# A change to a kernel

A Trainium2 kernel in Tile. Each change is traced through the code before it is run; then its result is given, and at the end why.

## The inputs

From the reference program:

~~~python
D_MODEL = 2048
BATCH = 1
SEQ = 256
DEPTH = 1
HEAD_DIM = 128
N_HEADS_A = 6
N_HEADS_B = 6
N_HEADS_C = 4
W_A = N_HEADS_A * HEAD_DIM
W_B = N_HEADS_B * HEAD_DIM
W_C = N_HEADS_C * HEAD_DIM
Q_RANK_A = 512
KV_RANK_A = 256
N_IDX_HEADS = 16
IDX_DIM = 64
TOPK_A_MAX = 256
MOBA_BLOCK = 256
MOBA_TOPK = 3
N_MEM = 256
N_ALIBI = N_HEADS_A + N_HEADS_B
N_GROUPS = 4
EXPERTS_PER_GROUP = 8
N_EXPERTS = N_GROUPS * EXPERTS_PER_GROUP
TOPK_IN_GROUP = 2
D_EXPERT = 512
Q_BLOCK = 128
ALPHA = (2 * DEPTH) ** 0.25
BETA = (8 * DEPTH) ** -0.25
NORM_EPS = 1e-5
NEG = -1e30
kernel_name = 'hybrid_dsa_moba_mem_hmoe_deepnorm'
~~~

The reference program's inputs, by name, type and shape:

~~~text
x: float32 [1, 256, 2048]
mem: float32 [1, 256, 2048]
w_mem_kv: float32 [2048, 1024]
w_in: float32 [1, 2048, 3664]
g_cq: float32 [1, 512]
g_ckv: float32 [1, 256]
g_kidx: float32 [1, 64]
b_kidx: float32 [1, 64]
w_uq: float32 [1, 512, 768]
w_uqi: float32 [1, 512, 1024]
w_ukv: float32 [1, 256, 1536]
w_up_a: float32 [1, 768, 2048]
w_up_b: float32 [1, 768, 2048]
w_up_c: float32 [1, 512, 2048]
w_gate: float32 [1, 2048, 6144]
b_gate: float32 [1, 6144]
w_o: float32 [1, 2048, 2048]
ln1_g: float32 [1, 2048]
ln1_b: float32 [1, 2048]
w_grp: float32 [1, 2048, 4]
b_grp: float32 [1, 4]
w_rt: float32 [1, 2048, 32]
b_rt: float32 [1, 32]
w1: float32 [1, 32, 2048, 512]
w3: float32 [1, 32, 2048, 512]
w2: float32 [1, 32, 512, 2048]
ln2_g: float32 [1, 2048]
ln2_b: float32 [1, 2048]
~~~

## The kernel

This version passes the check below. Parts that the changes do not touch are left out, as marked.

~~~python
from contextlib import ExitStack
import concourse.bass as bass
import concourse.tile as tile
from concourse import mybir
from concourse.masks import make_identity
from concourse._compat import with_exitstack
F32 = mybir.dt.float32
F32R = mybir.dt.float32r
BF16 = mybir.dt.bfloat16
I32 = mybir.dt.int32
U32 = mybir.dt.uint32
AF = mybir.ActivationFunctionType
ALU = mybir.AluOpType
AX = mybir.AxisListType
PSUM = bass.MemoryType.PSUM
P = 128
D = 2048
T = 256
NKT = D // P
HD = 128
HA, HB, HC = 6, 6, 4
NIH, IDIM = 16, 64
NM = 256
TOPK = T // 4
NG, EPG = 4, 8
NE = NG * EPG
DE = 512
SLOT = 32
NQ = NE // 4
ALPHA = 2.0 ** 0.25
EPS = 1e-5
BIG = 1e30
ISC = HD ** -0.5
SLOPES = [2.0 ** (-8.0 * i / (HA + HB)) for i in range(1, HA + HB + 1)]
W2D = 2 * D
NSK = 3
HALVES = 9, 11, 15
NW, NL = 36, 40
PRE = 2 * (NSK + 1)
WOL = (3, 9, 14, 20, 25, 31, 37, 43, 48, 53)
XL = (1, 5, 12, 18, 22)
KW = (6, 6, 6, 10, 4, 12)
SP, LATE = 3, 3
@with_exitstack
def hybrid_trunk(ctx: ExitStack, tc: tile.TileContext, xp, xT, memT, w_mem_kv, w_in, gq, gkv, g_kidx, b_kidx,
# ... lines 46 to 48 left out
    cst = ctx.enter_context(tc.tile_pool(name="cst", bufs=1))
    keep = ctx.enter_context(tc.tile_pool(name="keep", bufs=1))
    ident = cst.tile([P, P], F32, name="ident")
    make_identity(nc, ident)
    io = cst.tile([P, SLOT + 1], F32, name="io")
    nc.gpsimd.iota(io, pattern=[[1, SLOT + 1]], base=0, channel_multiplier=0, allow_small_or_imprecise_dtypes=True)
    io32, io1 = io[:, :SLOT], io[:, 1:]
    tri = cst.tile([P, P], BF16, name="tri")
    ones = cst.tile([P, P], BF16, name="ones")
    nc.vector.memset(ones, 1.0)
    nhalf = cst.tile([P, 1], F32, name="nhalf")
    nc.vector.memset(nhalf, -0.5)
    wb = ctx.enter_context(tc.tile_pool(name="wb", bufs=1))
    stt = wb.tile([P, 6 * 512], F32, name="stt")
    ph1 = ExitStack()
    cs1 = ph1.enter_context(tc.tile_pool(name="cs1", bufs=1, side="right"))
    gq_s = cs1.tile([P, 4], F32, name="gq_s")
    gkv_s = cs1.tile([P, 2], F32, name="gkv_s")
    bgd = ctx.enter_context(tc.tile_pool(name="drm", bufs=1, space=bass.MemoryType.DRAM)).tile([48, P], F32, name="bgd")
    g1p = cst.tile([P, NKT], F32, name="g1p")
    b1p = cst.tile([P, NKT], F32, name="b1p")
    g1n = cst.tile([P, NKT], F32, name="g1n")
    b1n = cst.tile([P, NKT], F32, name="b1n")
    wgr = cs1.tile([P, NKT, NW], F32, name="wgr")
    gw_s, bw_s = (cst.tile([P, NW], F32, name=n) for n in ("gw_s", "bw_s"))
    red = cs1.tile([P, 2, NW], F32, name="red")
    onf = cs1.tile([P, 1], F32, name="onf")
    def load_consts():
# ... lines 77 to 81 left out
        def turn():
            tp = pa.tile([P, 512], F32, name="bgt", tag="pa")
            nc.tensor.transpose(tp[:48, :P], bg_s, ident)
            nc.scalar.copy(bg_t, tp[:48, :P])
            nc.sync.dma_start(bgd, bg_t)
        later.append((20, turn))
# ... lines 88 to 92 left out
    def rsqrt_eps(pool, dst, src, scale, tag):
        t = pool.tile([P, 1], F32, name=f"re_{tag}", tag="re")
        nc.vector.tensor_scalar(t, src, scale, EPS, ALU.mult, ALU.add)
        nc.gpsimd.tensor_tensor(dst, t, nhalf, ALU.pow)
    wsp = ph1.enter_context(tc.tile_pool(name="wsp", bufs=3, side="right"))
    xms = [ExitStack(), ExitStack()]
    xmb, xma = (x.enter_context(tc.tile_pool(name=n, bufs=2, side="right")) for x, n in zip(xms[::-1], ("xmb", "xma")))
    k2 = ctx.enter_context(tc.tile_pool(name="k2", bufs=1))
    slots = [k2.tile([P, W2D], F32, name=f"wk{i}") for i in range(NSK)]
    mos = ExitStack()
    g8 = mos.enter_context(tc.tile_pool(name="g8", bufs=6))
    mo = mos.enter_context(tc.tile_pool(name="mo", bufs=4))
    wks = ExitStack()
    wk = wks.enter_context(tc.tile_pool(name="wk", bufs=2))
    ps1 = ExitStack()
    pj = ps1.enter_context(tc.tile_pool(name="pj", bufs=4, space=PSUM))
    pa = ps1.enter_context(tc.tile_pool(name="pa", bufs=3, space=PSUM))
    class Ring:
        def __init__(self, t, o, n, w):
            self.v, self.i = [t[:, o + k * w:o + (k + 1) * w] for k in range(n)], -1
        def __call__(self):
            self.i += 1
            return self.v[self.i % len(self.v)]
# ... lines 116 to 122 left out
        def __init__(self, H, L, per):
            self.Ht, self.Lt, self.per = H, L, per
        def H(self, kt, a=0, b=T):
            return self.Ht[kt // self.per][:, kt % self.per, a:b]
        def L(self, kt, a=0, b=T):
            return self.Lt[kt // self.per][:, kt % self.per, a:b]
    def split(h, l, src):
        nc.scalar.copy(h, src)
        nc.vector.tensor_tensor(l, src, h.bitcast(F32), ALU.subtract)
    def act_tiles(pool, nm):
        ts = [q.tile([P, 8, T], F32R, name=f"{nm}{n}", tag="a") for q, n in zip(pool, ("H0", "L0", "H1", "L1"))]
        return Act(ts[0::2], ts[1::2], 8)
    stg = Ring(stt, 0, 6, 512)
    def load_part(a, src, kt, n, nm, st=None):
        if st is None:
            st = stg()[:, :n * T].rearrange("p (k t) -> p k t", t=T)
        nc.sync.dma_start(st, src[:, kt:kt + n, :])
        o = kt % 8
        split(a.Ht[kt // 8][:, o:o + n, :], a.Lt[kt // 8][:, o:o + n, :], st)
    units = []
    R = {}
    def proj(src, c0, n, act, nkt, kind, evac, last=False, k0=0):
        state = {}
        kp = 2 if n == 256 else 1
        nu = nkt // kp
        for u in range(nu):
            def ld(u=u):
                st = state["s", u] = stg()
                R["ld"] = nc.sync.dma_start(st[:, :kp * n].rearrange("p (k n) -> p k n", k=kp),
                                  src[(k0 + u * kp) * P:(k0 + (u + 1) * kp) * P, c0:c0 + n].rearrange("(k p) n -> p k n", p=P))
            def sp(u=u):
                wh, wl = (wsp.tile([P, 512], F32R, name=t, tag=t) for t in ("wh", "wl"))
                split(wh[:, :kp * n], wl[:, :kp * n], state.pop(("s", u))[:, :kp * n])
                state[u] = (wh, wl)
            def mm(u=u, cs=(0, 1)):
                if u == 0:
                    state["ps"] = [pj.tile([P, 512], F32, name=f"ps{h}", tag="ps") for h in range(2 if kind == "S" or n > 256 else 1)]
                ps = state["ps"]
                a = act()
                for k in range(kp):
                    wh, wl = (t[:, k * n:(k + 1) * n] for t in state[u])
                    kt = k0 + u * kp + k
                    st_, sp_ = kt == k0, kt == k0 + nkt - 1
                    if kind == "W":
                        for b in range(n // P):
                            o = ps[b // 2][:, b % 2 * T:b % 2 * T + T]
                            hb, lb = wh[:, b * P:(b + 1) * P], wl[:, b * P:(b + 1) * P]
                            nc.tensor.matmul(o, hb, a.H(kt), start=st_ and b % 2 == 0, stop=False,
                                             skip_group_check=True)
                            nc.tensor.matmul(o, hb, a.L(kt), start=False, stop=False, skip_group_check=True)
                            nc.tensor.matmul(o, lb, a.H(kt), start=False, stop=sp_, skip_group_check=True)
                    else:
# ... lines 175 to 180 left out
            def run(u=u):
                mm(u, (0,) if last and u >= nu - 3 else (0, 1))
                if u < nu - 1:
                    return
                if not last:
                    return evac(state["ps"])
                evac(state["ps"], (0,))
                mm(u - 2, (1,))
                mm(u - 1, (1,))
                logit_step(len(WO) - 1, 0)
                mm(u, (1,))
                R["fin"] = state["ps"][1]
            units.append((ld, sp, run))
    def proj_cols(src, c0, ncols, act, nkt, kind, evac):
        for o in range(0, ncols, 512):
            n = min(512, ncols - o)
            proj(src, c0 + o, n, act, nkt, kind, lambda ps, o=o, n=n: evac(ps, o, n))
    A = {}
    A["x"] = act_tiles((xma, xma, xmb, xmb), "x")
    xst = [mo.tile([P, 8, T], F32, name=f"xst{i}", tag="a") for i in range(2)]
    X = lambda: A["x"]
    cqL = g8.tile([P, 8, T], F32R, name="cqL", tag="g")
    ckL = g8.tile([P, 8, T], F32R, name="ckL", tag="g")
# ... lines 204 to 206 left out
    wi = wk.tile([P, 2, NIH], F32, name="wi", bufs=1)
    bgb = wk.tile([P, 512], F32, name="bgb", bufs=1)
    bg_s = wk.tile([P, 48], F32, name="bg_s", bufs=1)
    bg_t = wk.tile([48, P], F32, name="bg_t", bufs=1)
    later = []
    def latent(ps, c, n, a, gs, nm):
        sq = t512()
        ss = wk.tile([P, 1], F32, name=f"ss_{nm}", tag="ss")
        nc.scalar.activation(sq[:, :n], ps, AF.Square, accum_out=ss)
        rs = wk.tile([P, 1], F32, name=f"rs_{nm}", tag="rs")
# ... lines 217 to 219 left out
        def rest():
            tp = pa.tile([P, 4, P], F32, name=f"tp_{nm}", tag="pa")
            kn = n // P
            for k in range(kn):
                nc.tensor.transpose(tp[:, k, :], cn[:, k * P:(k + 1) * P], ident)
            cg = t512().rearrange("p (k t) -> p k t", t=P)
            nc.vector.tensor_tensor(cg[:, :kn], tp[:, :kn], gs.unsqueeze(2).to_broadcast([P, kn, P]), ALU.mult)
            split(a.Ht[0][:, 0:kn, c * P:(c + 1) * P], a.Lt[0][:, 0:kn, c * P:(c + 1) * P], cg[:, :kn])
        later.append((10, rest))
    def ev_cq(ps):
        for c in range(2):
            latent(ps[c], c, 512, A["cq"], gq_s, f"cq{c}")
    def ev_ckv(ps):
        for c in range(2):
            st = wk.tile([P, 6], F32, name=f"kst{c}", tag="kst")
            mv = wk.tile([P, 2], F32, name=f"kmv{c}", tag="kmv")
            nc.vector.bn_stats(st, ps[c][:, 256:320])
            nc.vector.bn_aggr(mv, st)
            rs = wk.tile([P, 1], F32, name=f"krs{c}", tag="rs")
# ... lines 239 to 245 left out
            def rest(c=c, kc=kc):
                tp = pa.tile([P, 512], F32, name=f"ktp{c}", tag="pa")
                nc.tensor.transpose(tp[:, :P], kc.rearrange("p a b -> p (a b)"), ident)
                nc.scalar.copy(kiT[:, c * P:(c + 1) * P], tp[:, :P])
            later.append((10, rest))
            latent(ps[c][:, :256], c, 256, A["ckv"], gkv_s, f"kv{c}")
    proj(w_in, 0, 512, X, NKT, "S", ev_cq)
    proj(w_in, 512, 336, X, NKT, "S", ev_ckv)
    mkv = g8.tile([P, 8, T], F32, name="mkv", tag="g")
    mk = mkv[:, 0:4]
    mv_ = mkv[:, 4:8].rearrange("p (c a) b -> p c (a b)", c=2)
    def blk_evac(dst, scale=None):
        def ev(ps, o, n):
            for b in range(0, n // P, 2):
                d = dst(o // P + b)
                s = ps[b // 2].rearrange("p (k t) -> p k t", k=2)
                if (b // 2) % 2 == 0:
                    nc.scalar.mul(d, s, 1.0 if scale is None else scale)
                else:
                    nc.vector.tensor_scalar(d, s, 1.0 if scale is None else scale, None, ALU.mult)
        return ev
    def tok_evac(dst):
        def ev(ps, o, n):
            nc.scalar.copy(dst[:, 0, o:o + n], ps[0][:, :n])
            nc.vector.tensor_copy(dst[:, 1, o:o + n], ps[1][:, :n])
        return ev
    qct = g8.tile([P, 8, T], F32, name="qct", tag="g")
    proj_cols(w_in, 3152, 512, X, NKT, "W", blk_evac(lambda b: qct[:, b:b + 2], ISC))
    M = lambda: A["m"]
    proj(w_mem_kv, 0, 512, M, NKT, "W", lambda ps: blk_evac(lambda b: mk[:, b:b + 2])(ps, 0, 512))
    proj(w_mem_kv, 512, 512, M, NKT, "S", lambda ps: tok_evac(mv_)(ps, 0, 512))
    slots.append(keep.tile([P, W2D], F32, name="wkk"))
    qa, ka = (slots[3][:, h * D:(h + 1) * D].rearrange("p (k t) -> p k t", t=T) for h in range(2))
    va = va_[:, 0:6].rearrange("p (c a) b -> p c (a b)", c=2)
    CQ, CKV = (lambda: A["cq"]), (lambda: A["ckv"])
# ... lines 281 to 285 left out
    qb = g8.tile([P, 8, T], F32, name="qb", tag="g")
    kb = g8.tile([P, 8, T], F32, name="kb", tag="g")
# ... lines 288 to 294 left out
    def mk_vb():
        t = g8.tile([P, 8, T], F32, name="vb", tag="g")
        vbt["v"] = t[:, 0:6].rearrange("p (c a) b -> p c (a b)", c=2)
# ... lines 298 to 302 left out
    def by_chunk(t):
        return t.rearrange("p (c a) b -> p c (a b)", c=2)
    def gate_evac(ps, o, late):
        t = by_chunk(gt[o // 1024])
        for c in range(2):
            d = t[:, c, o % 1024:o % 1024 + 512]
            nc.vector.tensor_tensor(d, ps[c], bgb, ALU.add)
            if late:
                nc.scalar.activation(d, d, AF.Sigmoid)
    def load_bias(o):
        nc.sync.dma_start(bgb, bgd[o // P:o // P + 4, :].rearrange("a b -> (a b)").partition_broadcast(P))
    def gate_sigmoid(k, b):
        t = gt[k][:, 2 * b:2 * b + 2].rearrange("p k t -> p (k t)")
        nc.scalar.activation(t, t, AF.Sigmoid)
    GO = [0, 2, 4, 1, 3, 5]
# ... lines 318 to 321 left out
    O = {}
    mg = {}
    class OAct:
        def __init__(self, b0):
            self.b0 = b0
        def H(self, kt, a=0, b=T):
            return O["a"].H(self.b0 + kt, a, b)
        def L(self, kt, a=0, b=T):
            return O["a"].L(self.b0 + kt, a, b)
    def up_evac(br, s):
        def gslice(b):
            return by_chunk(gt[b * 2 + s // 2])[:, :, (s % 2) * 512:(s % 2) * 512 + 512]
        def turned(c):
            g0, m, o = gslice(0), mg["a"], (s % 2) * 4
            tp = pa.tile([P, 4, P], F32, name=f"mt{s}{c}", tag="pa")
            for k in range(4):
                nc.tensor.transpose(tp[:, k, :], g0[:, c, k * P:(k + 1) * P], ident)
            cs = slice(c * P, (c + 1) * P)
            split(m.Ht[s // 2][:, o:o + 4, cs], m.Lt[s // 2][:, o:o + 4, cs], tp)
        def ev(ps):
            g = gslice(br)
            for c in range(2):
                nc.vector.tensor_tensor(g[:, c], ps[c], g[:, c], ALU.mult)
            if br:
                g0 = gslice(0)
                nc.vector.tensor_tensor(g0, g0, g, ALU.add)
                if br == 2:
                    for c in range(2):
                        later.append((2 + c, lambda c=c: turned(c)))
# ... lines 351 to 355 left out
    WO = [(0, 512, 0), (512, 512, 4), (1024, 512, 8), (1536, 256, 12), (1792, 256, 14)]
    def load_x(i):
        o, w, kt = WO[i]
        for c in range(2):
            nc.sync.dma_start(x1p[c][:, kt:kt + w // P], xp[c * P:(c + 1) * P, kt:kt + w // P, :])
# ... lines 361 to 380 left out
    V = tc.keep_in_program_order
    def residual_sum(i, c, ps, half):
        _, w, kt = WO[i]
        nj = w // P
        a = x1p[c][:, kt:kt + nj]
        return nc.vector.scalar_tensor_tensor(a, a, 1.0 if half else ALPHA,
                                              ps[:, :w].rearrange("t (p j) -> t j p", j=nj), ALU.mult, ALU.add)
    def row_stats(c, k):
        return nc.vector.bn_stats(R["st"][:, c, k // 2, :], x1p[c][:, k:k + 2].rearrange("t j p -> t (j p)"))
    def last_steps(c, ps):
        V(residual_sum(len(WO) - 1, c, ps, 1))
        yield
        V(row_stats(c, NKT - 2))
        yield
        V(nc.vector.bn_aggr(mv1[:, c], R["st"][:, c]))
        yield
        V(nc.vector.tensor_scalar(re1[:, c:c + 1], mv1[:, c, 1:2], 1.0, EPS, ALU.mult, ALU.add))
        V(nc.gpsimd.tensor_tensor(rs1[:, c:c + 1], re1[:, c:c + 1], nhalf, ALU.pow))
        yield
        V(nc.vector.tensor_scalar(nm1[:, c:c + 1], mv1[:, c, 0:1], -1.0, None, ALU.mult))
        yield
    def logit_step(i, c, between=None):
        o, w, kt = WO[i]
        nj = w // P
        if i == 0 and c == 0:
            R["lg"] = pa.tile([P, 2, 256], F32, name="lg", tag="lg", bufs=1)
        lg = R["lg"]
        tp = pa.tile([P, 4, P], F32, name=f"xt{c}{i}", tag="pa")
        for j in range(nj):
            nc.tensor.transpose(tp[:, j, :], x1p[c][:, kt + j, :], ident)
        xt = R["xs"] if nj == 4 else R["xs"][:, 2 * c:2 * c + 2]
        V(nc.scalar.copy(xt[:, :nj], tp[:, :nj]))
        if between:
            between()
        for j in range(nj):
            nc.tensor.matmul(lg[:, c, :NW], xt[:, j, :], wgr[:, kt + j, :],
                             start=(kt + j == 0 and c == 0), stop=(kt + j == NKT - 1), skip_group_check=True)
    for half in range(2):
        for i, (o, w, _) in enumerate(WO):
            proj(w_o, o, w, lambda: mg["a"], NKT // 2, "S", wo_evac(i, half), half == 1 and i == len(WO) - 1, 8 * half)
    n7 = len(units)
    def idx_steps(c):
        if True:
            ws = P * (c + 1)
            sc = scs[c]
            for hp in range(0, 8, 2):
                pts = [pa.tile([P, 2, T], F32, name=f"ip{c}{hp}{j}", tag="pa") for j in range(2)]
# ... lines 428 to 439 left out
            m8 = wk.tile([P, 8], F32, name=f"m8{c}", tag="m8")
# ... lines 441 to 449 left out
    def head(nm, q, k, v, ob, bias, slope):
        pT = pTr().rearrange("p (k t) -> p k t", t=T)
        for c in range(2):
            ws = T if bias is None else P * (c + 1)
            sp = pa.tile([P, 512], F32, name=f"sp{nm}{c}", tag="pa")
# ... lines 455 to 460 left out
            nm_ = wk.tile([P, 1], F32, name=f"mx{nm}{c}", tag="mx")
            nc.vector.tensor_reduce(nm_, s[:, :ws], AX.X, ALU.max, negate=True)
            p = sr() if bias is None else s
            sm = wk.tile([P, 1], F32, name=f"sm{nm}{c}", tag="sm")
            nc.scalar.activation(p[:, :ws], s[:, :ws], AF.Exp, bias=nm_, accum_out=sm)
            rc = wk.tile([P, 1], F32, name=f"rc{nm}{c}", tag="rc")
# ... lines 467 to 469 left out
            tp = pa.tile([P, 2, P], F32, name=f"pp{nm}{c}", tag="pa")
            n = ws // P
            for j in range(n):
                nc.tensor.transpose(tp[:, j, :], p[:, j * P:(j + 1) * P], ident)
            nc.scalar.copy(pT[:, :n, c * P:(c + 1) * P], tp[:, :n])
            yield
        op = pa.tile([P, 512], F32, name=f"op{nm}", tag="pa")
# ... lines 477 to 483 left out
    def hsl(h):
        return slice(h * HD, (h + 1) * HD)
    def attn_A(h):
        return head(f"a{h}", qa[:, h, :], ka[:, h, :], lambda sc, h=h: va[:, sc, hsl(h)], h,
                            lambda c: R[f"da{c}"], SLOPES[2 * h])
    def attn_C(h):
        return head(f"c{h}", qct[:, h, :], mk[:, h, :], lambda sc, h=h: mv_[:, sc, hsl(h)], HA + HB + h,
                            None, None)
    def attn_B(h):
        return head(f"b{h}", qb[:, h, :], kb[:, h, :], lambda sc, h=h: vbt["v"][:, sc, hsl(h)], HA + h,
                            lambda c: dist[c], SLOPES[2 * h + 1])
# ... lines 495 to 497 left out
    def step():
        k = 0
        while k < min(2, len(fill)):
            try:
                next(fill[k])
                k += 1
            except StopIteration:
                fill.pop(k)
    def emit(lo, hi, filler=False):
        for i in range(lo, hi):
            for k, lead in ((0, 5), (1, 2)):
                while emitted[k] < min(len(units), i + 1 + lead):
                    u = emitted[k]
                    if k == 0 and u in hooks:
                        hooks[u]()
                    units[u][k]()
# ... lines 514 to 517 left out
            for n, f in todo:
                if n > 1:
                    later.append((n - 1, f))
                else:
                    f()
            if filler and i % SP == 0:
                step()
    def keep_warm(n, t=None):
        if t is None:
            t = pa.tile([P, P], F32, name="warm", tag="pa")
        for _ in range(n):
            nc.tensor.matmul(t, ones, ones, start=True, stop=True)
        return t
    def load_m(q):
        if q == 0:
            A["m"] = act_tiles((mo,) * 4, "m")
        load_part(A["m"], memT, 2 * q, 2, "m")
    def routers():
# ... lines 536 to 548 left out
        def sums():
            ps = pa.tile([P, 2, NW], F32, name="psr", tag="pa")
            nc.tensor.matmul(ps, onf.to_broadcast([P, P]), red, start=True, stop=True)
            nc.vector.tensor_copy(gw_s, ps[:, 0, :])
            nc.vector.tensor_tensor(bw_s, ps[:, 1, :], bw_s, ALU.add)
        later.append((6, sums))
    LAST = [(0, 1024), (1024, 512), (1536, 512)]
    class Stream:
        def __init__(self, first):
            self.i, self.slot, self.free, self.done, self.once, self.ln = 0, {}, [], set(), set(), None
            u = []
            for q in range(NQ):
                u += [(k, q, c, e) for c in range(2) for k in "13" for e in range(4)]
                if first and q == NQ - 1:
                    u += [("n", q, k, (n, h)) for n, (_, w) in enumerate(LAST) for k in range(2) for h in range(w // 512)]
                else:
                    u += [("2", q, k, e) for k in range(2) for e in range(4)]
            if first:
                a, b, c = HALVES
                self.jobs = [(k, h) for k in u[:a] for h in ((0, 2), (2, 4))] + [(k, (0, 4)) for k in u[a:b - 1]]
# ... lines 569 to 572 left out
        def add(self, ts, once=False):
            self.free += [(t, None) for t in ts]
            if once:
                self.once |= {id(t) for t in ts}
        def ready(self):
            k, h = self.jobs[self.i]
            if k in self.slot:
                old = self.slot[k][1]
            else:
                if self.ln is not None and k[1] == NQ - 1 and (k[0] == "n" or k[2] == 1):
                    self.free = [f for f in self.free if f[0] is not self.ln]
                if not self.free:
                    return False
                old = self.free[0][1]
            return old is None or (old, h[1] - 1) in self.done
        def load(self):
            if R.get("ld") is None:
                return self.load_now()
            with tc.issue_after(R["ld"].ins):
                self.load_now()
        def load_now(self):
            assert self.ready()
            k, part = self.jobs[self.i]
            self.i += 1
            if k not in self.slot:
                self.slot[k] = self.free.pop(0)
            t = self.slot[k][0]
            kind, q, c, e = k
            if kind == "n":
# ... lines 602 to 618 left out
        def need(self, key):
            while key not in self.slot or any(j[0] == key for j in self.jobs[self.i:self.i + 12]):
                self.load()
            return self.slot[key][0]
        def used(self, keys, n=4):
            for k in keys:
                t = self.slot[k][0]
                if (k, 0) not in self.done and id(t) not in self.once:
                    self.free.append((t, k))
                self.done |= {(k, i) for i in range(n)}
            while self.i < len(self.jobs) and self.ready():
                self.load()
    main = Stream(True)
    main.add(slots)
    for i in range(8):
        hooks[2 * i] = lambda i=i: load_part(A["x"], xT, 2 * i, 2, "x",
# ... lines 635 to 650 left out
    for n, i in enumerate(GO):
        gt[i] = g8.tile([P, 8, T], F32, name=f"g{i}", tag="g")
        for k in range(gu):
            emit(n4 + n * gu + k, n4 + n * gu + k + 1, True)
            if n == LATE and k % 2 and k // 2 < 4 * LATE:
                gate_sigmoid(GO[k // 8], k // 2 % 4)
            if n >= LATE and k % 8 == 4 and main.i < PRE:
                main.load()
            if n == 4 and k == 4:
                routers()
        if n == LATE - 1:
# ... lines 662 to 668 left out
    g16 = ctx.enter_context(tc.tile_pool(name="g16", bufs=1, reuse_waits="tile"))
    slots += [g16.tile([P, W2D], F32, name=f"wg{i}") for i in range(4)]
    wx = g16.tile([P, W2D], F32, name="wx")
    x1n = [[stt[:, o:o + 1024].rearrange("t (k p) -> t k p", p=P) for o in v] for v in ((0, 1024), (2048,))]
    x1p = [wx[:, c * D:(c + 1) * D].rearrange("t (k p) -> t k p", p=P) for c in range(2)]
    w2k = ctx.enter_context(tc.tile_pool(name="w2k", bufs=2, reuse_waits="tile"))
    cs2 = ctx.enter_context(tc.tile_pool(name="cs2", bufs=1, reuse_waits="tile"))
    mv1 = cs2.tile([P, 2, 2], F32, name="mv1")
    rs1, nm1, re1, nb1 = (cs2.tile([P, 2], F32, name=n) for n in ("rs1", "nm1", "re1", "nb1"))
    lgt = cs2.tile([P, 2, NL], F32, name="lgt")
    nc.vector.memset(lgt, -3e38)
    R["xs"] = w2k.tile([P, 4, P], F32, name="xs", bufs=1)
    R["st"] = w2k.tile([P, 2, 8, 6], F32, name="st1", bufs=1)
    main.ln = slots[-1]
    main.add(slots[NSK + 1:])
    for i in range(n6, n7):
        emit(i, i + 1)
        k = i - n6
        if k == (n7 - n6) // 2 - 1:
            xms[0].close()
            ap = ctx.enter_context(tc.tile_pool(name="ap", bufs=1, reuse_waits="tile"))
            acc2 = ap.tile([P, W2D], F32, name="acc")
            main.add([acc2], True)
        if k in XL:
            with tc.issue_after(R["ld"].ins):
                load_x(XL.index(k))
        if k in WOL:
            main.load()
    xms[1].close()
    yp_ = ctx.enter_context(tc.tile_pool(name="yb", bufs=1, reuse_waits="tile"))
    yb2 = yp_.tile([P, W2D], F32, name="yb")
    main.add([yb2], True)
    gl, el = lgt[:, :, NE:], lgt[:, :, :NE]
    gv, ev = (cs2.tile([P, 2, 8], F32, name=n) for n in ("gv", "ev"))
    gi = ei = cs2.tile([P, 2, 8], U32, name="ei")
    gne = cs2.tile([P, 2, NG], F32, name="gne")
    def normalise(c, *ss):
        for s in ss:
            v = x1p[c][:, 4 * s:4 * s + 4]
            d = x1n[c][s // 2][:, :, 64 * (s % 2):64 * (s % 2) + 64]
            if s < 3:
                vd = [(v.rearrange("t j (p a) -> t a j p", a=2), d.rearrange("t (a j) p -> t a j p", a=2))]
            else:
                vd = [(v[:, 2 * h:2 * h + 2].rearrange("t j (p b) -> t b j p", b=4),
                       d[:, :, 32 * h:32 * h + 32].rearrange("t (b j) p -> t b j p", b=4)) for h in range(2)]
            for v, d in vd:
                V(nc.scalar.activation(d, v, AF.Identity, scale=rs1[:, c:c + 1], bias=nb1[:, c:c + 1]))
# ... lines 716 to 752 left out
    pp = pa.tile([P, 2, NE], F32, name="pos", tag="pa")
    R["ld"] = None
    main.load()
    steps = {"a": route_steps(0), "b": last_steps(1, R["fin"]), "c": route_steps(1)}
    for k in "aaabab":
        next(steps[k])
    warm = keep_warm(KW[0])
    logit_step(len(WO) - 1, 1, lambda: keep_warm(KW[1], warm))
    normalise(0, 2, 3)
    main.add([wx])
    main.load()
    keep_warm(KW[2], warm)
    for k in "ababab":
        next(steps[k])
    ph1.close()
    rt = ctx.enter_context(tc.tile_pool(name="rt", bufs=1, reuse_waits="tile"))
    xgp = ctx.enter_context(tc.tile_pool(name="xgp", bufs=1, reuse_waits="tile"))
    x1n[1].append(xgp.tile([P, 8, P], F32, name="x1n"))
    xg = xgp.tile([P, NKT, P], F32, name="xg")
    xsf = R["xs"].rearrange("p a b -> p (a b)")
    rows = xsf[:32, 256:512]
    R["ld"] = None
    acc = [acc2[:, c * D:(c + 1) * D] for c in range(2)]
    yb, hb, tmp = (yb2[:, a:b] for a, b in ((0, D), (D, D + DE), (D + 2 * DE, D + 3 * DE)))
    hT = yb2[:, D + DE:D + 2 * DE].rearrange("p (k t) -> p k t", k=4)
    nc.sync.dma_start(rows, ln_rows)
    PS = {}
    def psum2():
        ps1.close()
        for n, b in (("py", 4), ("phh", 1), ("pm", 1)):
            PS[n] = ctx.enter_context(tc.tile_pool(name=n, bufs=b, space=PSUM, reuse_waits="tile"))
    o2 = rt.tile([P, 2, 2, NE], BF16, name="o2")
    o12 = rt.tile([P, 2, NE], BF16, name="o12")
    posm1 = rt.tile([P, 2, NE], F32, name="posm1")
    S0 = rt.tile([P, 2, 4, SLOT], F32, name="S0")
    for k in "aaaa":
        next(steps[k])
    keep_warm(KW[3], warm)
    for k in "caca":
        next(steps[k])
    main.load()
    comb = rt.tile([P, 2, NE], F32, name="comb")
    ez = rt.tile([P, 2, NL], F32, name="ez")
    gs = rt.tile([P, 2], F32, name="gs")
    es = rt.tile([P, 2], F32, name="es")
    def weights():
        for sl, m in ((slice(NE, NL), gv), (slice(0, NE), ev)):
            n = sl.stop - sl.start
            nc.vector.tensor_tensor(ez[:, :, sl], lgt[:, :, sl], m[:, :, 0:1].to_broadcast([P, 2, n]), ALU.subtract)
        V(nc.scalar.activation(ez, ez, AF.Exp))
        nc.vector.tensor_reduce(gs, ez[:, :, NE:], AX.X, ALU.add)
        nc.vector.tensor_tensor(ez[:, :, :NE], ez[:, :, :NE], o12, ALU.mult)
        nc.vector.tensor_reduce(es, ez[:, :, :NE], AX.X, ALU.add)
        nc.vector.tensor_tensor(es, es, gs, ALU.mult)
        nc.vector.reciprocal(es, es)
        nc.vector.tensor_tensor(comb, ez[:, :, :NE], es.unsqueeze(2).to_broadcast([P, 2, NE]), ALU.mult)
        pc = pa.tile([P, 512], F32, name="cnt", tag="lg", bufs=1)
        nc.tensor.matmul(pc[:, :NE], ones, o12[:, 0], start=True, stop=False)
        nc.tensor.matmul(pc[:, :NE], ones, o12[:, 1], start=False, stop=True)
        nc.vector.tensor_reduce(mxc, pc[:, :NE], AX.X, ALU.max)
        nc.vector.tensor_scalar(thr[:, :7], io1[:, :7], float(SLOT), mxc, ALU.mult, ALU.is_lt)
        nc.vector.tensor_reduce(nrf, thr[:, :7], AX.X, ALU.add)
        nc.vector.tensor_copy(nri, nrf)
    mxc = rt.tile([P, 1], F32, name="mxc")
    thr = rt.tile([P, 8], F32, name="thr")
    nrf = rt.tile([P, 1], F32, name="nrf")
    nri = rt.tile([P, 1], I32, name="nri")
    st2 = rt.tile([P, 2, 4, 6], F32, name="st2")
    def row_bcast(ps, r):
        for k in range(2):
            nc.tensor.matmul(ps[:, k * 256:(k + 1) * 256], ident[0:32, r + k:r + k + 1].to_broadcast([32, P]), rows,
                             start=True, stop=True)
    def residual(s):
        gb, bb = (PS["py"].tile([P, 512], F32, name=f"{n}{s}", tag="yp") for n in ("gb", "bb"))
        row_bcast(gb, 2 * s)
        row_bcast(bb, 8 + 2 * s)
        for c in range(2):
            a = acc[c][:, s * 512:(s + 1) * 512]
            nc.vector.tensor_tensor(tmp.rearrange("t (p j) -> t j p", j=8),
                                    x1n[c][s // 2][:, :, 64 * (s % 2):64 * (s % 2) + 64],
                                    gb.rearrange("t (p j) -> t j p", j=8), ALU.mult)
            nc.vector.tensor_tensor(tmp, tmp, bb, ALU.add)
            nc.vector.scalar_tensor_tensor(a, tmp, ALPHA, a, ALU.mult, ALU.add)
    def stats2(c, o, w):
        for k in range(o // 512, (o + w) // 512):
            nc.vector.bn_stats(st2[:, c, k, :], acc[c][:, k * 512:(k + 1) * 512])
    def moe_round(ws, first):
        def select(q):
            nc.vector.tensor_tensor(S0, posm1[:, :, 4 * q:4 * q + 4].unsqueeze(3).to_broadcast([P, 2, 4, SLOT]),
                                    io1.unsqueeze(1).unsqueeze(1).to_broadcast([P, 2, 4, SLOT]), ALU.is_equal)
            return S0
        def gather(S, k4, gp, c, pin=lambda i: i):
            for j in range(4):
                pin(nc.tensor.matmul(gp[:, j, :], x1n[c][k4 // 2][:, 4 * (k4 % 2) + j, :], S[:, c].rearrange("p e s -> p (e s)"),
                                     start=(c == 0 and j == 0), stop=(c == 1), skip_group_check=True))
        def gathered(xg, k4, gp, pin=lambda i: i):
            for j in range(4):
                kt = k4 * 4 + j
                if j % 2:
                    pin(nc.scalar.activation(xg[:, kt], gp[:, j], AF.Identity, scale=g1n[:, kt:kt + 1],
                                             bias=b1n[:, kt:kt + 1]))
                else:
                    nc.vector.tensor_scalar(xg[:, kt], gp[:, j], g1n[:, kt:kt + 1], b1n[:, kt:kt + 1],
                                            ALU.mult, ALU.add)
        def scatter(q, S):
            Sc = S
            ScT = xsf[:, :256].rearrange("p (c t) -> p c t", c=2)
            tp = (pa.tile([P, 2, P], F32, name="sct0", tag="pa") if first and q == 0 else
                  PS["pm"].tile([P, 2, P], F32, name=f"sct{q}", tag="lt"))
            nc.vector.tensor_tensor(Sc, S, comb[:, :, 4 * q:4 * q + 4].unsqueeze(3).to_broadcast([P, 2, 4, SLOT]),
                                    ALU.mult)
            for c in range(2):
                nc.tensor.transpose(tp[:, c, :], Sc[:, c].rearrange("p e s -> p (e s)"), ident)
            nc.scalar.copy(ScT, tp)
            return ScT
        def prepare(q):
            S = select(q)
            for k4 in range(4):
                gp = PS["pm"].tile([P, 4, P], F32, name=f"gp{q}{k4}", tag="lt" if k4 % 2 else "lg")
                for c in range(2):
                    gather(S, k4, gp, c)
                gathered(xg, k4, gp)
            return S
        def hidden(q, c, k, xg, h, j0=0, j1=8):
            keys = [(k, q, c, e) for e in range(4)]
            wt = [ws.need(x).rearrange("p (j n) -> p j n", j=8) for x in keys]
            for j in range(j0, j1):
                for e in range(4):
                    nc.tensor.matmul(h[32 * e:32 * e + 32, :], xg[:, 8 * c + j, 32 * e:32 * e + 32],
                                     wt[e][:, j, :], start=(c == 0 and j == 0), stop=(c == 1 and j == 7),
                                     skip_group_check=True)
            ws.used(keys, j1 // 2)
        def combine(q, o, w, yp, ScT, then=None, cps=None):
            sln = slice(o, o + w)
            y = yb[:, sln]
            if (o // 512) % 2 and then is None:
                nc.vector.tensor_copy(y, yp[:, :w])
            else:
                nc.scalar.copy(y, yp[:, :w])
            for c in range(2):
                if cps:
                    nc.tensor.matmul(cps[c], ScT[:, c, :], y, start=False, stop=True)
                    then(c)
                    continue
                cp = PS["pm"].tile([P, 512], F32, name=f"cp{q}{o}{c}", tag="lg" if c else "lt")
                nc.tensor.matmul(cp[:, :w], ScT[:, c, :], y, start=True, stop=True)
                if first and q == 0:
                    nc.vector.tensor_copy(acc[c][:, sln], cp[:, :w])
                else:
                    nc.vector.tensor_tensor(acc[c][:, sln], acc[c][:, sln], cp[:, :w], ALU.add)
        if first:
            S = S0
            g0 = [pj.tile([P, 4, P], F32, name=f"g0{k}", tag="ps") for k in range(4)]
            for k4 in range(2):
                gather(S, k4, g0[k4], 0)
            keep_warm(KW[4], warm)
            for _ in steps["c"]:
                pass
            keep_warm(KW[5], warm)
        else:
            nx = prepare(0)
        for q in range(NQ):
            if first and q == 0:
                h1, h3 = (pa.tile([P, DE], F32, name=f"h{k}0", tag="pa") for k in (1, 3))
                for k4 in range(2):
                    gather(S, k4, g0[k4], 1)
                    gathered(xg, k4, g0[k4], V)
                hidden(0, 0, "1", xg, h1, 0, 2)
                hidden(0, 0, "1", xg, h1, 2, 4)
                for k4 in range(2, 4):
                    gather(S, k4, g0[k4], 0, V)
                    gather(S, k4, g0[k4], 1)
                    gathered(xg, k4, g0[k4], V)
                    if k4 == 2:
                        hidden(0, 0, "1", xg, h1, 4)
                weights()
                hidden(0, 0, "3", xg, h3)
                hidden(0, 1, "1", xg, h1)
                hidden(0, 1, "3", xg, h3)
            else:
                S = nx
                h1 = PS["phh"].tile([P, DE], F32, name=f"h1{q}", tag="h1")
                h3 = PS["phh"].tile([P, DE], F32, name=f"h3{q}", tag="h3")
                for c in range(2):
                    hidden(q, c, "1", xg, h1)
                    hidden(q, c, "3", xg, h3)
                    if first and c == 0 and q <= 4:
                        residual(q - 1)
                    if first and c == 0 and q == NQ - 1:
                        load_ln2()
            ScT = scatter(q, S)
            nc.scalar.activation(hb, h1, AF.Silu)
            nc.vector.tensor_tensor(hb, hb, h3, ALU.mult)
            if first and q == 0:
                psum2()
            tp = PS["pm"].tile([P, 4, P], F32, name=f"ht{q}", tag="lt")
            for k in range(4):
                nc.tensor.transpose(tp[:, k, :], hb[:, k // 2 * 256 + k % 2:(k // 2 + 1) * 256:2], ident)
            nc.vector.tensor_copy(hT, tp)
            if q + 1 < NQ and not (first and q == 0):
                nx = prepare(q + 1)
            def yp_tile(n):
                return PS["py"].tile([P, 512], F32, name=f"yp{q}{n}", tag="yp")
            if first and q == NQ - 1:
                return last_slices(q, hT, ScT, yp_tile, combine)
            yps = [yp_tile(n) for n in range(4)]
            for k in range(2):
                keys = [("2", q, k, e) for e in range(4)]
                wt = [ws.need(x).rearrange("p (j n) -> p j n", j=2) for x in keys]
                for j in range(2):
                    for n in range(4):
                        for e in range(4):
                            nc.tensor.matmul(yps[n][32 * e:32 * e + 32, :], hT[:, 2 * k + j, 32 * e:32 * e + 32],
                                             wt[e][:, j, n * 512:(n + 1) * 512], start=(k + j == 0), stop=(k + j == 2),
                                             skip_group_check=True)
                ws.used(keys)
                if first and q == 0 and k == 0:
                    nx = prepare(1)
            for n in range(4):
                combine(q, n * 512, 512, yps[n], ScT)
    def last_slices(q, hT, ScT, yp_tile, combine):
        wt = {k: t.rearrange("p (e j n) -> p e j n", j=2, n=LAST[k[3][0]][1])
              for k, (t, _) in main.slot.items() if k[0] == "n"}
        assert main.i == len(main.jobs) and len(wt) == 2 * sum(w // 512 for _, w in LAST)
        def go(after, combine=combine):
            for n, (o, w) in enumerate(LAST):
                yps = [yp_tile(f"{n}{i}") for i in range(w // 512)]
                ne = W2D // (2 * w)
                for k in range(2):
                    for j in range(2):
                        for i, yp in enumerate(yps):
                            for e in range(4):
                                nc.tensor.matmul(yp[32 * e:32 * e + 32, :], hT[:, 2 * k + j, 32 * e:32 * e + 32],
                                                 wt["n", q, k, (n, e // ne)][:, e % ne, j, i * 512:(i + 1) * 512],
                                                 start=(k + j == 0), stop=(k + j == 2), skip_group_check=True)
                for i, yp in enumerate(yps):
                    after(o // 512 + i, lambda o=o + 512 * i, yp=yp, **kw: combine(q, o, 512, yp, ScT, **kw))
        return go
    def load_ln2():
        for i, t in enumerate(ln2):
            for s in range(4):
                ps = PS["py"].tile([P, 512], F32, name=f"l2p{i}{s}", tag="yp")
                row_bcast(ps, 16 + 8 * i + 2 * s)
                nc.scalar.copy(t[:, s * 512:(s + 1) * 512], ps)
    def second_norm():
        for c in range(2):
            nc.vector.bn_aggr(mv2[:, c], st2[:, c])
            nc.vector.tensor_scalar(re2[:, c:c + 1], mv2[:, c, 1:2], 1.0, EPS, ALU.mult, ALU.add)
            nc.gpsimd.tensor_tensor(rs2[:, c:c + 1], re2[:, c:c + 1], nhalf, ALU.pow)
            nc.vector.scalar_tensor_tensor(nb2[:, c:c + 1], mv2[:, c, 0:1], -1.0, rs2[:, c:c + 1], ALU.mult, ALU.mult)
        g2, b2 = ln2
        plan = [("B", 0), ("C", 2), ("B", 4), ("E", 6), ("B", 1), ("E", 3), ("B", 5), ("B", 7)]
        for path, i in plan:
            c, sl = i % 2, slice((i // 2) * 512, (i // 2 + 1) * 512)
            a = acc[c][:, sl]
            if path == "B":
                nc.vector.scalar_tensor_tensor(a, a, mv2[:, c, 0:1], g2[:, sl], ALU.subtract, ALU.mult)
                nc.vector.scalar_tensor_tensor(a, a, rs2[:, c:c + 1], b2[:, sl], ALU.mult, ALU.add)
            else:
                nc.scalar.activation(a, a, AF.Identity, scale=rs2[:, c:c + 1], bias=nb2[:, c:c + 1])
                (nc.gpsimd if path == "C" else nc.vector).tensor_tensor(a, a, g2[:, sl], ALU.mult)
                nc.gpsimd.tensor_tensor(a, a, b2[:, sl], ALU.add)
            nc.sync.dma_start(out[c * P:(c + 1) * P, sl], a)
    mv2 = rt.tile([P, 2, 2], F32, name="mv2")
    nm2, re2, rs2, nb2 = (rt.tile([P, 2], F32, name=n) for n in ("nm2", "re2", "rs2", "nb2"))
    dg = yb2[:, D:D + DE].rearrange("p (k t) -> p k t", t=P)
    V2 = tc.keep_in_program_order
    def fast_tail(go):
        g2, b2 = ln2
        ws = {}
        def piece(c, i):
            return acc[c][:, i * 512:(i + 1) * 512]
        def prefill(c, i, t):
            ws[c, i] = t
            V2(nc.tensor.matmul(t, ident, b2[:, i * 512:(i + 1) * 512], start=True, stop=False))
        def chain(c):
            V2(nc.vector.bn_stats(st2[:, c, 3, :], sums[c]))
            V2(nc.vector.bn_aggr(mv2[:, c], st2[:, c]))
            V2(nc.vector.tensor_scalar(re2[:, c:c + 1], mv2[:, c, 1:2], 1.0, EPS, ALU.mult, ALU.add))
            V2(nc.gpsimd.tensor_tensor(rs2[:, c:c + 1], re2[:, c:c + 1], nhalf, ALU.pow))
            V2(nc.vector.tensor_scalar(nm2[:, c:c + 1], mv2[:, c, 0:1], -1.0, None, ALU.mult))
        def after(i, comb_):
            if i < 3:
                comb_()
                for c in range(2):
                    stats2(c, i * 512, 512)
                    if (c, i) != (1, 2):
                        nc.vector.tensor_tensor(piece(c, i), piece(c, i), g2[:, i * 512:(i + 1) * 512], ALU.mult)
                if i == 2:
                    for c in range(2):
                        V2(nc.tensor.matmul(sums[c], ident, piece(c, 3), start=True, stop=False))
                    for c in range(2):
                        prefill(c, 0, PS["pm"].tile([P, 512], F32, name=f"w{c}0", tag="lg" if c else "lt"))
                return
            comb_(then=chain, cps=sums)
        sums = [PS["phh"].tile([P, 512], F32, name=f"sum{c}", tag=f"h{1 + 2 * c}") for c in range(2)]
        go(after)
        for c, i in ((0, 1), (0, 2), (1, 1)):
            prefill(c, i, PS["py"].tile([P, 512], F32, name=f"w{c}{i}", tag="yp"))
        for c in range(2):
            V2(nc.scalar.activation(nb2[:, c:c + 1], rs2[:, c:c + 1], AF.Identity, scale=nm2[:, c:c + 1]))
            V2(nc.scalar.activation(dg[:, c], ident, AF.Identity, scale=nb2[:, c:c + 1]))
            if c == 0:
                V2(nc.scalar.activation(dg[:, 2], ident, AF.Identity, scale=rs2[:, 0:1]))
        for c, i in ((0, 0), (0, 2), (1, 0), (1, 1), (0, 1)):
            whole = (c, i) == (0, 1)
            V2(nc.tensor.matmul(ws[c, i], dg[:, c], g2[:, i * 512:(i + 1) * 512], start=False, stop=not whole))
            if whole:
                V2(nc.tensor.matmul(ws[c, i], dg[:, 2], piece(c, i), start=False, stop=True))
        def store(c, i):
            nc.sync.dma_start(out[c * P:(c + 1) * P, i * 512:(i + 1) * 512], piece(c, i))
        def first_op(c, i):
            a = piece(c, i)
            V2(nc.vector.scalar_tensor_tensor(a, sums[c] if i == 3 else a, mv2[:, c, 0:1], g2[:, i * 512:(i + 1) * 512],
                                              ALU.subtract, ALU.mult))
        def last_op(c, i):
            a = piece(c, i)
            V2(nc.vector.scalar_tensor_tensor(a, a, rs2[:, c:c + 1], ws.get((c, i), b2[:, i * 512:(i + 1) * 512]),
                                              ALU.mult, ALU.add))
            store(c, i)
        first_op(0, 3)
        first_op(1, 3)
        last_op(0, 3)
        first_op(1, 2)
        for c, i in ((0, 0), (1, 3), (0, 2), (1, 2), (1, 0), (1, 1)):
            last_op(c, i)
        V2(nc.scalar.copy(piece(0, 1), ws[0, 1]))
        store(0, 1)
    ln2 = [main.ln[:, :D], main.ln[:, D:]]
    go = moe_round(main, True)
    nr = nc.values_load(nri[0:1, 0:1], min_val=0, max_val=7)
    with tc.If(nr > 0) as cmp:
        go(lambda i, comb_: comb_())
        with tc.For_i(0, nr, 1):
            nc.vector.tensor_scalar(posm1, posm1, -float(SLOT), None, ALU.add)
            more = Stream(False)
            more.add([t for t in slots if t is not main.ln] + [wx])
            moe_round(more, False)
        for c in range(2):
            stats2(c, 0, D)
        second_norm()
    with cmp.Else():
        fast_tail(go)
def layout(inp):
    import numpy as np
    a = {k: np.asarray(v) for k, v in inp.items()}
    def act(v):
        return np.ascontiguousarray(v[0].T.reshape(NKT, P, T).transpose(1, 0, 2))
    def cols(v):
        return np.ascontiguousarray(v.reshape(-1, P).T)
    def perm(v):
        v = v.reshape(D, -1)
        lo = v[:1536].reshape(3, P, 4, -1).transpose(1, 0, 2, 3).reshape(P, 12, -1)
        hi = v[1536:].reshape(2, P, 2, -1).transpose(1, 0, 2, 3).reshape(P, 4, -1)
        return np.ascontiguousarray(np.concatenate([lo, hi], axis=1))
    wgr = perm(np.concatenate([a["w_rt"][0], a["w_grp"][0]], axis=1))
    bgr = np.concatenate([a["b_rt"][0], a["b_grp"][0]])
    return [
        ("xp", perm(a["x"][0].T).transpose(2, 1, 0)), ("xT", act(a["x"])), ("memT", act(a["mem"])), ("w_mem_kv", a["w_mem_kv"]),
        ("w_in", a["w_in"][0]), ("gq", cols(a["g_cq"][0])), ("gkv", cols(a["g_ckv"][0])),
        ("g_kidx", a["g_kidx"][0]), ("b_kidx", a["b_kidx"][0]), ("w_uq", a["w_uq"][0]), ("w_uqi", a["w_uqi"][0]),
        ("w_ukv", a["w_ukv"][0]), ("w_up_a", a["w_up_a"][0]), ("w_up_b", a["w_up_b"][0]),
        ("w_up_c", a["w_up_c"][0]), ("w_gate", a["w_gate"][0]), ("bg", cols(a["b_gate"][0])), ("w_o", a["w_o"][0]),
        ("w_gr", wgr),
        ("b_gr", bgr),
        ("ln1_gp", perm(a["ln1_g"][0])[:, :, 0]), ("ln1_bp", perm(a["ln1_b"][0])[:, :, 0]), ("w1", a["w1"][0]), ("w3", a["w3"][0]),
        ("w2", a["w2"][0]),
        ("ln_rows", np.concatenate([a[k][0].reshape(8, 256) for k in ("ln1_g", "ln1_b", "ln2_g", "ln2_b")])),
    ]
_OUTS = [((T, D), 'float32')]
def kernel(**inputs):
# ... lines 1124 to 1130 left out
    for name, a in layout(inputs):
        a = _np.ascontiguousarray(a)
        arrays[f"in_{name}_dram"] = a
        args.append(nc.dram_tensor(f"in_{name}_dram", a.shape, _mybir.dt.from_np(a.dtype), kind="ExternalInput").ap())
    for i, (shape, dtype) in enumerate(_OUTS):
        dt = _mybir.dt.from_np(_np.dtype(dtype))
        args.append(nc.dram_tensor(f"out_{i}_dram", shape, dt, kind="ExternalOutput").ap())
# ... lines 1138 to 1142 left out
~~~

## The check

Each version is built for the chip and then run in the instruction-level simulator with its race detector on. The run must end, and the outputs must be finite and agree with the reference within bounds. A version can fail by a data race, a semaphore race, a deadlock, NaN or inf, wrong values, a read of memory that it has not written, or a refusal by the build. The simulator fills memory that was never written with NaN and refuses most reads of bytes that still belong to an earlier tile. Tile gives a tile its slot at its first write; tiles of one tag take their slots in the order in which the code first writes them, while other ready work may be reordered; a deadlock over slots is found when the kernel is built.

## Change 1, to the kernel above

~~~diff
--- before.py
+++ after.py
@@ -900,6 +900,17 @@
                     nc.vector.tensor_copy(acc[c][:, sln], cp[:, :w])
                 else:
                     nc.vector.tensor_tensor(acc[c][:, sln], acc[c][:, sln], cp[:, :w], ALU.add)
+        def activated(q, S, h1, h3):
+            ScT = scatter(q, S)
+            nc.scalar.activation(hb, h1, AF.Silu)
+            nc.vector.tensor_tensor(hb, hb, h3, ALU.mult)
+            if first and q == 0:
+                psum2()
+            tp = PS["pm"].tile([P, 4, P], F32, name=f"ht{q}", tag="lt")
+            for k in range(4):
+                nc.tensor.transpose(tp[:, k, :], hb[:, k // 2 * 256 + k % 2:(k // 2 + 1) * 256:2], ident)
+            nc.vector.tensor_copy(hT, tp)
+            return ScT
         if first:
             S = S0
             g0 = [pj.tile([P, 4, P], F32, name=f"g0{k}", tag="ps") for k in range(4)]
@@ -940,21 +951,18 @@
                         residual(q - 1)
                     if first and c == 0 and q == NQ - 1:
                         load_ln2()
-            ScT = scatter(q, S)
-            nc.scalar.activation(hb, h1, AF.Silu)
-            nc.vector.tensor_tensor(hb, hb, h3, ALU.mult)
-            if first and q == 0:
-                psum2()
-            tp = PS["pm"].tile([P, 4, P], F32, name=f"ht{q}", tag="lt")
-            for k in range(4):
-                nc.tensor.transpose(tp[:, k, :], hb[:, k // 2 * 256 + k % 2:(k // 2 + 1) * 256:2], ident)
-            nc.vector.tensor_copy(hT, tp)
+                        def rest():
+                            hidden(q, 1, "1", xg, h1)
+                            hidden(q, 1, "3", xg, h3)
+                            return last_slices(q, hT, activated(q, S, h1, h3), combine)
+                        return rest
+            if first and q == 2:
+                R["nr"] = nc.values_load(nri[0:1, 0:1], min_val=0, max_val=7)
+            ScT = activated(q, S, h1, h3)
             if q + 1 < NQ and not (first and q == 0):
                 nx = prepare(q + 1)
             def yp_tile(n):
                 return PS["py"].tile([P, 512], F32, name=f"yp{q}{n}", tag="yp")
-            if first and q == NQ - 1:
-                return last_slices(q, hT, ScT, yp_tile, combine)
             yps = [yp_tile(n) for n in range(4)]
             for k in range(2):
                 keys = [("2", q, k, e) for e in range(4)]
@@ -970,13 +978,13 @@
                     nx = prepare(1)
             for n in range(4):
                 combine(q, n * 512, 512, yps[n], ScT)
-    def last_slices(q, hT, ScT, yp_tile, combine):
+    def last_slices(q, hT, ScT, combine):
         wt = {k: t.rearrange("p (e j n) -> p e j n", j=2, n=LAST[k[3][0]][1])
               for k, (t, _) in main.slot.items() if k[0] == "n"}
         assert main.i == len(main.jobs) and len(wt) == 2 * sum(w // 512 for _, w in LAST)
         def go(after, combine=combine):
             for n, (o, w) in enumerate(LAST):
-                yps = [yp_tile(f"{n}{i}") for i in range(w // 512)]
+                yps = [PS["py"].tile([P, 512], F32, name=f"yp{q}{n}{i}", tag="yp") for i in range(w // 512)]
                 ne = W2D // (2 * w)
                 for k in range(2):
                     for j in range(2):
@@ -1079,10 +1087,11 @@
         V2(nc.scalar.copy(piece(0, 1), ws[0, 1]))
         store(0, 1)
     ln2 = [main.ln[:, :D], main.ln[:, D:]]
-    go = moe_round(main, True)
-    nr = nc.values_load(nri[0:1, 0:1], min_val=0, max_val=7)
+    rest = moe_round(main, True)
+    state = main.i, dict(main.slot), list(main.free), set(main.done)
+    nr = R["nr"]
     with tc.If(nr > 0) as cmp:
-        go(lambda i, comb_: comb_())
+        rest()(lambda i, comb_: comb_())
         with tc.For_i(0, nr, 1):
             nc.vector.tensor_scalar(posm1, posm1, -float(SLOT), None, ALU.add)
             more = Stream(False)
@@ -1092,7 +1101,8 @@
             stats2(c, 0, D)
         second_norm()
     with cmp.Else():
-        fast_tail(go)
+        main.i, main.slot, main.free, main.done = state
+        fast_tail(rest())
 def layout(inp):
     import numpy as np
     a = {k: np.asarray(v) for k, v in inp.items()}
~~~

### Trace

1. The hunks, in order.
 - Hunk A moves the block scatter, Silu, multiply, `psum2()`, transposes and hT copy into `activated(q, S, h1, h3)`. It touches pm tag "lt", hb, hT, xsf and S0.
 - Hunk B makes `moe_round(main, True)` return a closure `rest` at q = 7, c = 0, after `load_ln2()`. `rest` runs the c = 1 half of `hidden` for h1 and h3 (phh tags "h1", "h3"), then `activated`, then `last_slices`. It also moves `values_load` to q = 2.
 - Hunk C drops `yp_tile` from `last_slices`; the py tile "yp" is made directly.
 - Hunk D saves `main.i`, slot, free and done, and calls `rest()` inside the If and again inside the Else, with the state restored between.

2. Is `activated` the same for q = 0..6? The old sequence was scatter, Silu, multiply, `psum2()` if q = 0, then transposes into "lt" and the copy to hT. The new body has the same lines in the same order and returns ScT, which the caller binds in `ScT = activated(q, S, h1, h3)`. At q = 0, `scatter` takes its tile from pa (`if first and q == 0`) before `psum2()` closes ps1, as needed. For the rounds with `first` false, q = 7 also goes through this line and on to the `yps` code, as before.

3. Is nri written before the moved read? `weights()` at q = 0 ends with `nc.vector.tensor_copy(nri, nrf)`. `values_load` is traced at q = 2, so that write is traced earlier and Tile orders the pair. `nrf` comes from the reduce of `thr[:, :7]`, whose seven columns the line above writes. Nothing printed rewrites nri later, so 0..7 remains the value.

4. Does the `rest` closure bind correctly? It is defined inside `if first and c == 0 and q == NQ - 1` and the function returns at once, so q = 7, S = nx, h1 and h3 stay fixed. In the main round the old `ScT` step for q = 7 is now reached only through `activated` inside `rest`. In `last_slices` the name `yp_tile` has gone from the signature and from the only use, so no dangling name is left.

5. Is the stream state right on the second call? After the c = 0 half of q = 7, the eight c = 0 units have been used. `ready()` drops `main.ln` from the free list for c = 1 and "n" units, leaving eight cycling buffers (nine with wx, less ln). The c = 1 units (4 + 4) take them, so the eight "n" units (4 + 2 + 2) wait for `ws.used` of the c = 1 keys, and that now happens inside the branch. The snapshot copies slot, free and done; `self.done |=` and `free.pop(0)` in the If act on the originals. In the Else the copies are reinstalled and the same eight loads are issued again. The assert `main.i == len(main.jobs) and len(wt) == 8` therefore sees the same counts twice. `load_now` is partly left out; the printed lines keep no other counter.

6. Are the weight buffers safe in the extra rounds? `more.add([t for t in slots if t is not main.ln] + [wx])` overwrites buffers that "n" weights occupied in the If. The reads by `go` are traced first and the tiles are fixed views, so Tile's access history orders them. ln2 was filled by `load_ln2` before the If and is not in that list.

7. What about the PSUM tiles that now cross the If? At q = 7, `h1 = PS["phh"].tile(..., tag="h1")` and h3 are allocated outside, and their first write (c = 0, j = 0, start=True) is outside too. phh has `bufs=1` per tag (`("phh", 1)`), so each tag owns one bank. Formerly the last reads, Silu for h1 and the multiply for h3, came before `with tc.If(nr > 0)`. Both tiles could be released before either branch.
 Now the accessors of h17 and h37 are:
 - outside: the c = 0 matmuls;
 - in the If: the c = 1 matmuls, Silu and the multiply;
 - in the Else: the c = 1 matmuls, Silu and the multiply again, on the same tile objects.

8. Who asks for those slots inside the branches? In the If, the `For_i` body calls `moe_round(more, False)`. Its q = 0 takes the `else:` arm, `PS["phh"].tile([P, DE], F32, name=f"h1{q}", tag="h1")`, and `hidden` writes it first. With one slot, that write must wait for the release of the old h17. A release depends on all accessors of its tile, and two groups of those accessors are in the Else, traced after this block. An If block is scheduled as one unit, so Else instructions cannot be moved in front of the loop body.
 Thus the loop's h1 waits for a release that waits for Else instructions, and those come only after the If block. The same holds for h3. This is a cycle over slots at build time, whatever nr is when the kernel runs.

9. Could the release be made per branch, so that the old tile dies in the If? If it were placed after the whole conditional instead, the Else would be stuck too: `sums` takes tags "h1" and "h3", and `V2(nc.tensor.matmul(sums[c], ...))` writes them at i = 2 inside the Else. Only a release split per branch would save both. The Trainium skill does not say that such a split exists. The stated rule for a release, all accessors, points the other way.

10. Do other rotating tiles cross the conditional? gp tiles of `prepare(7)` are read at q = 6 and finished; the "yp" tiles of `load_ln2` are copied out before the If; sct7, ht7, cp and yp tiles are first written inside `rest` in each branch under fresh objects. xs, hb, hT, S0, acc2 and yb2 are not re-allocated. Only h1 and h3 are both live across and re-requested within.

11. Does the accumulation itself hold? In either branch the c = 1 matmuls use start=False on banks that the c = 0 half started. PSUM keeps the data and written bits, nothing printed writes those banks between, and only one branch runs. S0 is multiplied by comb once per executed branch. The values would be right if the build got through.

12. Weighing. The arithmetic, the state snapshot and the early register load close. The fault met first is the slot cycle: h17 and h37 in single-buffer tags stay live until the Else, while the If's loop asks for the same tags. It does not depend on the schedule and would be found when the kernel is built. The doubt is whether Tile releases an outer tile separately in each branch. The forecast is a deadlock over slots at build.

Verdict before the run: it deadlocks (chance of passing: 27 in 100).

### Result

The version deadlocked.

~~~text
DeadlockException: Deadlock detected!
Tile h10_10483 (needed by I-10417, BassTileLoopBlock from kernel.py::1095) is waiting for a slot of tag 'h1' of pool 'phh' (bufs=1); all of that tag's slots are held by h17_10118.
If the tiles on a line above must be live at the same time, raise bufs= for their tag or give some of them another tag.
  line 1148, in kernel: with _tile.TileContext(nc) as tc:
~~~

## Trying a fix

Step 8 found this: h10_10483, the h1 tile of the extra round at q = 0, needs the single phh slot that h17_10118 keeps until the Else. Step 9 names the second request, `sums`. Both branches must reuse the outer h1 and h3 tiles, as all eight PSUM banks are taken.

~~~diff
--- before.py
+++ after.py
@@ -943,6 +943,10 @@
             else:
                 S = nx
-                h1 = PS["phh"].tile([P, DE], F32, name=f"h1{q}", tag="h1")
-                h3 = PS["phh"].tile([P, DE], F32, name=f"h3{q}", tag="h3")
+                if first:
+                    h1 = PS["phh"].tile([P, DE], F32, name=f"h1{q}", tag="h1")
+                    h3 = PS["phh"].tile([P, DE], F32, name=f"h3{q}", tag="h3")
+                    R["h13"] = h1, h3
+                else:
+                    h1, h3 = R["h13"]
                 for c in range(2):
                     hidden(q, c, "1", xg, h1)
@@ -1054,5 +1058,5 @@
                 return
             comb_(then=chain, cps=sums)
-        sums = [PS["phh"].tile([P, 512], F32, name=f"sum{c}", tag=f"h{1 + 2 * c}") for c in range(2)]
+        sums = R["h13"]
         go(after)
         for c, i in ((0, 1), (0, 2), (1, 1)):
~~~

No branch requests a phh slot any more, so h17 and h37 may live past the conditional. DE is 512, so the shapes agree. Each new use begins with start=True after the Silu or multiply has read the tile, and Tile orders these accesses. PSUM use stays at eight banks. The remaining risks are a fault the deadlock hid, such as the twice-traced loads or the early register, and the dependencies of one PSUM tile across branches and the loop. Chance of passing: 77 in 100.

The patched version passed the check.

The run confirms that the patched version builds and passes, though it was not run on a chip. The patch cures the fault: no branch requests a `phh` slot. All of the change stays. The loop's reuse waits for the same reads that a single slot imposed. "Both branches must reuse the outer h1 and h3 tiles" is too strong: copying the c = 0 partial sums to SBUF before the If and adding them in each branch could be another way, given room in SBUF; it was not tried. Neither hunk was tested alone. The output does not say which branch ran, so the pass need not bear on the values of both.

## Why change 1 failed

The rule that decides is Tile's: a release depends on all of a tile's accessors, and an If block is scheduled as one unit.

In the kernel before the change, Silu and the multiply read h1 and h3 before `with tc.If(nr > 0)`. Both slots could be freed there, so the loop in the If and `sums` in the Else could each take them.

On a chip. The build stops while the instructions are being ordered, so no program exists and nothing reaches a chip.

The trace in hindsight. The forecast was right, and step 8 decided it. The result settles the doubt of steps 9 and 12: Tile did not release the outer tile separately in each branch.

Step 10 needs a correction of detail: the cp and yp tiles are first written in `go`, which `rest()` returns and the same branch calls, not inside `rest`.

That tag "h3" would block likewise is likely, since the message names only 'h1'. The clash in step 9 between `sums` and the same tags in the Else was not run by itself, and the patched version lacks both requests. Step 5 relied on the partly left-out `load_now`; the patched version passes with that snapshot.

To carry over. When a change leaves a tile that is written before an If with uses in the Else, count it as live through the whole conditional, and until its last use if that comes later. Then list every request for its tag that the code makes in that span, the If, its loops and the Else included, and compare with the tag's `bufs`.
